# A change to a kernel

A Trainium2 kernel in raw Bass for eight cores. Each change is traced through the code before it is run; then its result is given, and at the end why.

## The inputs

From the reference program:

~~~python
D_MODEL = 1024
BATCH = 4
SEQ = 8192
DEPTH = 1
HEAD_DIM = D_MODEL // 16
N_ATTN_HEADS = 12
N_GMLP_GROUPS = 4
GMLP_DIM = HEAD_DIM
ATTN_WIDTH = N_ATTN_HEADS * HEAD_DIM
GMLP_WIDTH = N_GMLP_GROUPS * GMLP_DIM
MIX_WIDTH = ATTN_WIDTH + GMLP_WIDTH
IN_WIDTH = 3 * ATTN_WIDTH + 2 * GMLP_WIDTH
CHUNK = 128
BLOCK = 128
DILATED_PATTERNS = ((128, 1), (512, 4), (2048, 16))
D_FF = 4 * D_MODEL
EPS = 1e-6
def setup_inputs(seed: int = 0) -> dict:
    key = jax.random.key(seed)
    ks = jax.random.split(key, 16)
    f32 = jnp.float32
    nrm = lambda k, shape, scale: jax.random.normal(k, shape, f32) * scale
    G, C = N_GMLP_GROUPS, GMLP_DIM
    return {
        "x": nrm(ks[0], (BATCH, SEQ, D_MODEL), 1.0),
        "norm1_g": 1.0 + nrm(ks[1], (DEPTH, D_MODEL), 0.02),
        "w_in": nrm(ks[2], (DEPTH, D_MODEL, IN_WIDTH), D_MODEL ** -0.5),
        "sgu_ln_g": 1.0 + nrm(ks[3], (DEPTH, G, C), 0.02),
        "sgu_ln_b": nrm(ks[4], (DEPTH, G, C), 0.02),
        "sgu_w": nrm(ks[5], (DEPTH, G, CHUNK, CHUNK), CHUNK ** -0.5),
        "sgu_b": 1.0 + nrm(ks[6], (DEPTH, G, CHUNK), 0.02),
        "attn_out_g": 1.0 + nrm(ks[7], (DEPTH, ATTN_WIDTH), 0.02),
        "gmlp_out_g": 1.0 + nrm(ks[8], (DEPTH, GMLP_WIDTH), 0.02),
        "w_out": nrm(ks[9], (DEPTH, MIX_WIDTH, D_MODEL), MIX_WIDTH ** -0.5),
        "norm2_g": 1.0 + nrm(ks[10], (DEPTH, D_MODEL), 0.02),
        "w_ff1": nrm(ks[11], (DEPTH, D_MODEL, D_FF), D_MODEL ** -0.5),
        "w_ff2": nrm(ks[12], (DEPTH, D_FF, D_MODEL), D_FF ** -0.5),
        "final_norm_g": 1.0 + nrm(ks[13], (D_MODEL,), 0.02),
    }
~~~

## The kernel

This version passes the check below. Parts that the changes do not touch are left out, as marked.

~~~python
import math
import numpy as np
import concourse.bass as bass
import concourse.mybir as mybir
from concourse.bass_utils import run_bass_kernel_spmd
F32 = mybir.dt.float32
BF16 = mybir.dt.bfloat16
AF = mybir.ActivationFunctionType
ALU = mybir.AluOpType
AX = mybir.AxisListType
EPS = 1e-6
PATTERNS = (1, 4, 16)
# ... lines 13 to 44 left out
def ticks(keys, step=1):
    return {k: (i + 1) * step for i, k in enumerate(keys)}
def build_program():
    nc = bass.Bass("TRN2", target_bir_lowering=False)
    def din(name, shape):
        return nc.dram_tensor(name, shape, F32, kind="ExternalInput").ap()
# ... lines 51 to 58 left out
    w_ff1 = din("w_ff1", [8, 128, 8, 512])
    w_ff2 = din("w_ff2", [2, 8, 128, 4, 512])
# ... lines 61 to 72 left out
    w1s = nc.dram_tensor("w1s", [8, 128, 8, 512], BF16, kind="Internal").ap()
    w2s = nc.dram_tensor("w2s", [2, 8, 128, 4, 512], BF16, kind="Internal").ap()
# ... lines 75 to 205 left out
    ss_done, rs_done, xs_done, xtr_done = sem("ss_done"), sem("rs_done"), sem("xs_done"), sem("xtr_done")
    hnT_act, hnT_dve = sem("hnT_act"), sem("hnT_dve")
    wuz_in = sem("wuz_in")
    wk_in, wv_in = [sem("wk_in%d" % i) for i in range(6)], [sem("wv_in%d" % i) for i in range(2)]
    h_mm, h_act, h_dve = sem("h_mm"), sem("h_act"), sem("h_dve")
    khs_out = [sem("khs_out%d" % i) for i in range(2)]
    vrs_out = [sem("vrs_out%d" % i) for i in range(2)]
    wsT_done, rows_mm, rows_done, bb_done, ones1_done = sem("wsT_done"), sem("rows_mm"), sem("rows_done"), sem("bb_done"), sem("ones1_done")
    uz_mm, gelu_done = sem("uz_mm"), sem("gelu_done")
    zsq_done, msum_done, qsum_done, mean_done, m2_done = sem("zsq_done"), sem("msum_done"), sem("qsum_done"), sem("mean_done"), sem("m2_done")
    var_done, rsl_done, zsub_done, zn_done = sem("var_done"), sem("rsl_done"), sem("zsub_done"), sem("zn_done")
    mix_mm, lngm_done, addb_done = sem("mix_mm"), sem("lngm_done"), sem("addb_done")
    gmn_done, rg_done, gst_done = sem("gmn_done"), sem("rg_done"), sem("gst_done")
    gst_out = sem("gst_out")
    wqk_in = [sem("wqk_in%d" % i) for i in range(2)]
    wt_in = [sem("wt_in%d" % i) for i in range(2)]
    vones_done = sem("vones_done")
    w1s_out = [sem("w1s_out%d" % i) for i in range(8)]
    w2s_out = [sem("w2s_out%d" % i) for i in range(8)]
    kss_out = [sem("kss_out%d" % i) for i in range(2)]
    kh_in = [sem("kh_in%d" % i) for i in range(2)]
    v_in = [[sem("v_in%d_%d" % (i, j)) for j in range(5)] for i in range(2)]
    fill_mm, pj_done = sem("fill_mm"), sem("pj_done")
    qk_mm, exp_done, bias_done, pv_mm, acc_done = sem("qk_mm"), sem("exp_done"), sem("bias_done"), sem("pv_mm"), sem("acc_done")
    lnd_done, rec_done, attn_done = sem("lnd_done"), sem("rec_done"), sem("attn_done")
    att_out = sem("att_out")
    wof_in, wo_done = [sem("wof_in%d" % i) for i in range(2)], sem("wo_done")
    mixT_in = [sem("mixT_in%d" % i) for i in range(2)]
    g2_in, gf_in = sem("g2_in"), sem("gf_in")
    x_in = [sem("x_in%d" % i) for i in range(8)]
    sq_done, lnra_done, ra_done = sem("sq_done"), sem("lnra_done"), sem("ra_done")
    lnA_done, uz_done, lnv_done = sem("lnA_done"), sem("uz_done"), sem("lnv_done")
    lnrg_done, ln2_done, lnf_done = sem("lnrg_done"), sem("ln2_done"), sem("lnf_done")
    h1_done, ss2_done, r2_done, hn2_done, hn2T_done = sem("h1_done"), sem("ss2_done"), sem("r2_done"), sem("hn2_done"), sem("hn2T_done")
    W1_in = [sem("W1_in%d" % i) for i in range(NW1)]
    W2_in = [sem("W2_in%d" % i) for i in range(NW2)]
    ff1_mm, relu_done, aT_done, ff2_mm, h2_done = sem("ff1_mm"), sem("relu_done"), sem("aT_done"), sem("ff2_mm"), sem("h2_done")
    ssf_done, ssft_done, rf_done, ot_done = sem("ssf_done"), sem("ssft_done"), sem("rf_done"), sem("ot_done")
    out_sem = [sem("out_st%d" % i) for i in range(2)]
    def group(j):
        return j % 3, j // 3
    def x_dst(a):
        kind, r = group(a // 4)
        kb = r * 4 + a % 4
        if kind == 2:
            return hnTh[r % 2][:, :, a % 4 * 128:(a % 4 + 1) * 128]
        return (hnT0, hnT1)[kind][:, :, kb * 128:(kb + 1) * 128]
    def group_wait(eng, j):
        eng.wait_ge(hnT_act, 2 * j + 2)
# ... lines 255 to 265 stand in the diff
    def h_tiles(J):
        v = lambda j: [("v", j, r, half) for r in range(4) for half in range(2)]
        if 0 <= J - 1 < 12 and (J - 1) not in GG_IX:
            t = [("k", J - 1, m) for m in range(6)] + v(J - 1)
            return [t[0:4], t[4:7], t[7:11], t[11:14]]
        if J - 4 in GG_IX:
            return [v(J - 4)[2 * i:2 * i + 2] for i in range(4)]
        return [[], [], [], []]
    HT = [t for J in range(15) for ts in h_tiles(J) for t in ts]
    HT_IX = {k: i for i, k in enumerate(HT)}
    VG = [t[1] for t in HT if t[0] == "v" and t[2:] == (0, 0)]
    VG_IX = {j: i for i, j in enumerate(VG)}
    def h_left(eng, h):
        if h % 2 == 0:
            eng.wait_ge(h_act, h // 2 + 1)
        else:
            eng.wait_ge(h_dve, h // 2 + 1)
    def h_dst(eng, k, h):
        bank = 2 + h % 2
        if k[0] == "k":
            rnd, m = group(k[1])[1], k[2]
            if rnd >= 1:
                eng.wait_ge(khs_out[m // 3], 16 * rnd)
            return hst[m // 3][:, m % 3, :], ps[:, bank, :]
        g = VG_IX[k[1]]
        if g >= 2:
            eng.wait_ge(vrs_out[g % 2], 16 * (g // 2))
        return vst[g % 2][:, 3 * k[3]:3 * k[3] + 3, k[2], :], ps[:, bank, 0:384].rearrange("p (q c) -> p q c", c=128)
    UZ = []
    for J in range(16):
        if 0 <= J - 4 < 12 and (J - 4) in GG_IX:
            UZ.append(("gt", J - 4, 0))
        if 0 <= J - 1 < 12 and (J - 1) in GG_IX:
            UZ += [("uz", J - 1, i) for i in range(4)]
    UZ_IX = {k: i for i, k in enumerate(UZ)}
    UZ_N = ticks([k for k in UZ if k[0] == "uz"])
    def uz_left(eng, n):
        k = UZ[n]
        if k[0] == "uz":
            eng.wait_ge(uz_done, UZ_N[k])
        else:
            eng.wait_ge(gst_done, GG_IX[k[1]] + 1)
    SLOTS = [(P, k) for P in range(12) for k in range(24)]
    PJ = [(kk, t) for t in range(4) for kk in (1, 0)]
    NF = 8
    def prologue_items(T, q):
        items = []
        b, half = divmod(q, 2)
# ... lines 314 to 318 left out
    def slot_fill(P, k):
# ... lines 320 to 322 left out
        elif k % 3 == 0 and P < 11:
# ... lines 324 to 354 left out
    def fill_left(eng, k):
        if k[0] == "pj":
            eng.wait_ge(pj_done, PJ_N[k])
        elif k[0] == "sm":
            eng.wait_ge(lnra_done, k[1] + 1)
            eng.wait_ge(lnrg_done, k[1] + 1)
        elif k in H1_N:
            eng.wait_ge(h1_done, H1_N[k])
        elif k[0] == "th":
            eng.wait_ge(hn2T_done, TH_N[k])
        else:
            eng.wait_ge(relu_done, k[1] * 32 + k[2] + 1)
    def v_parts(Q):
        return 5 if PATTERNS[Q % 3] == 4 else 2
    V_IN = {(Q, i): 16 * len([R for R in range(Q % 2, Q + 1, 2) if i < v_parts(R)]) for Q in range(36) for i in range(v_parts(Q))}
    def w1_buf(n):
        return n % NW1
    W1_N = {n: 16 * (n // NW1 + 1) for n in range(64)}
    def f1_bank(f):
        return (4, 5, 0, 1, 2, 3)[f % 6]
    def f1_wait(eng, T, f):
        if (T, f) in F1_IX:
            eng.wait_ge(ff1_mm, F1_IX[(T, f)] + 1)
        else:
            eng.wait_ge(fill_mm, FILL_IX[("f1", T, f, 0)] + 1)
    def q_groups(d):
        if d == 1:
            return [[(0, 16 + 4 * g + j) for j in range(4)] for g in range(4)]
        if d == 4:
            return [[(r, 4 + j) for j in range(4)] for r in range(4)]
        return [[(4 * g + j, 1) for j in range(4)] for g in range(4)]
    def qk_tiles(d, u):
        (r, b), (r1, b1) = q_groups(d)[u // 2][2 * (u % 2):2 * (u % 2) + 2]
        if r1 == r:
            return [(r, b - 1, 0, b, 1), (r, b, 128, b, 2), (r, b1, 384, b1, 1)]
        return [(r, b - 1, 0, b, 1), (r, b, 128, b, 1), (r1, b1 - 1, 256, b1, 1), (r1, b1, 384, b1, 1)]
    def pv_tiles(d, u):
        (r, b), (r1, b1) = q_groups(d)[u // 2][2 * (u % 2):2 * (u % 2) + 2]
        if r1 == r:
            return [(r, b, 128, 0, 2, True, False), (r, b - 1, 0, 0, 1, False, True), (r, b1, 384, 1, 1, False, True)]
        return [(r, b - 1, 0, 0, 1, True, False), (r, b, 128, 0, 1, False, True),
                (r1, b1 - 1, 256, 1, 1, True, False), (r1, b1, 384, 1, 1, False, True)]
    def queries(t, d, r, b, n):
        if d == 1:
            return t[:, b * 128:(b + n) * 128]
        if d == 4:
            return t[:, b * 512:(b + n) * 512].rearrange("p (c r i) -> p r c i", r=4, i=8)[:, r, :, :]
        return t[:, :].rearrange("p (c r i) -> p r c i", r=16, i=8)[:, r, :, :]
# ... lines 403 to 408 stand in the diff
            kb = r * 4 + a % 4
            src = x_halo if kind == 2 else x_own
            row0 = kb * 128 + (2048 if kind == 1 else 0)
            if a >= 4:
                sp.wait_ge(ss_done, a - 3)
                sp.wait_ge(xs_done, a - 3)
            sp.dma_start(out=xt[a % 4][:], in_=src[row0:row0 + 128, :]).then_inc(xt_in[a % 4], 16)
        def store_k(rnd, i):
            for m in range(3 * i, 3 * i + 3):
                h_left(sp, HT_IX[("k", 3 * rnd + 2, m)])
            sp.dma_start(out=khs[:, rnd, 3 * i:3 * i + 3, :], in_=hst[i][:]).then_inc(khs_out[i], 16)
        def store_v(j):
            h_left(sp, HT_IX[("v", j, 3, 0)])
            h_left(sp, HT_IX[("v", j, 3, 1)])
            kind, r = group(j)
            row0 = r * 512 + (2048, 4096, 0)[kind]
            sp.dma_start(out=vrs[:, row0:row0 + 512, :].rearrange("q (n r) c -> n q (r c)", r=4),
                         in_=vst[VG_IX[j] % 2][:].rearrange("n q r c -> n q (r c)")).then_inc(vrs_out[VG_IX[j] % 2], 16)
        def store_gate(j):
            G = GG_IX[j]
            sp.wait_ge(gst_done, G + 1)
            sp.dma_start(out=mixs[row_tile(j), :, 6:8, :], in_=gst[:]).then_inc(gst_out, 16)
        sp.dma_start(out=g1bc[:], in_=g1_d).then_inc(g1_in, 16)
        for a in range(4):
            load_x_tile(a)
        for i, (dst, src) in enumerate(((wsf, ws_d), (tri, tri_d), (lng, lng_d), (lnb, lnb_d), (bsT, bs_d))):
            sp.dma_start(out=dst[:], in_=src).then_inc(gconst_in[i], 16)
        sp.dma_start(out=hm[:], in_=hmask_d).then_inc(hm_in, 16)
        sp.dma_start(out=gcol[:], in_=gcol_d).then_inc(gcol_in, 16)
        for J in range(16):
            for i in range(4):
                n = J * 4 + i
                if n + 4 < 48:
                    load_x_tile(n + 4)
                if i >= 2 and J in (3, 6, 9, 12):
                    store_k(J // 3 - 1, i - 2)
                if i == 0 and 1 <= J < 15:
                    j = J - 2 if J - 2 in VG_IX and J - 2 not in GG_IX else J - 5
                    if j in VG_IX:
                        store_v(j)
                if i == 2 and J - 4 in GG_IX:
                    store_gate(J - 4)
        def load_k(P):
            s, p = divmod(P, 6)
            if s == 0:
                src = khs[:, :, p, :]
            else:
                sp.wait_ge(kss_out[P % 2], 48)
                src = kss[p].rearrange("q (t n) -> q t n", n=512)
            sp.dma_start(out=kT[P % 2][:, 0:2048].rearrange("p (t n) -> p t n", n=512), in_=src).then_inc(kh_in[P % 2], 16)
        def load_v(Q):
# ... lines 460 to 469 left out
            elif d == 1:
# ... lines 471 to 481 left out
        def issue_w1(T, g):
            n = T * 8 + g
            if n < 8:
                sp.wait_ge(w1s_out[g], 16)
            if n >= NW1:
                f1_wait(sp, (n - NW1) // 8, (n - NW1) % 8 * 4 + 3)
            sp.dma_start(out=W1b[w1_buf(n)][:], in_=w1s[g]).then_inc(W1_in[w1_buf(n)], 16)
        def issue_w2(T, u):
            n = T * 16 + u
            h, g = units2[u]
            if n < 16:
                sp.wait_ge(w2s_out[g], 16 * (h + 1))
            if n >= NW2:
                sp.wait_ge(ff2_mm, (n - NW2 + 1) * 4)
            sp.dma_start(out=W2b[n % NW2][:], in_=w2s[h, g]).then_inc(W2_in[n % NW2], 16)
# ... lines 497 to 506 left out
        sp.wait_ge(ss_done, 48)
# ... lines 508 to 514 left out
        for P in range(12):
# ... lines 516 to 595 left out
        sp.wait_ge(out_sem[1], 256)
    def pool_program(gp):
        def z_center(j):
            G = GG_IX[j]
            zv = guz[group(j)[0]][:, :, 256:512].rearrange("p b (g c) -> p b g c", c=64)
            gp.wait_ge(mean_done, G + 1)
            gp.wait_ge(zsq_done, G + 1)
            gp.tensor_tensor(out=zv, in0=zv, in1=mean[:, G % 2, :].rearrange("p (b g) -> p b g", g=4).unsqueeze(3).broadcast_to([128, 4, 4, 64]),
                             op=ALU.subtract).then_inc(zsub_done, 1)
        def gate_shift(j):
            G = GG_IX[j]
            gp.wait_ge(lngm_done, G + 1)
            if G == 0:
                gp.wait_ge(bb_done, 4)
            gp.tensor_tensor(out=mb[:], in0=mb[:], in1=bb[:, :].unsqueeze(1).broadcast_to([128, 4, 256]), op=ALU.add).then_inc(addb_done, 1)
        def gate(j):
            G = GG_IX[j]
            gp.wait_ge(addb_done, G + 1)
            if G >= 1:
                gp.wait_ge(uz_mm, UZ_IX[("gt", GG[G - 1], 0)] + 1)
            gp.tensor_tensor(out=gmn[:], in0=mb[:], in1=guz[group(j)[0]][:, :, 0:256], op=ALU.mult).then_inc(gmn_done, 1)
        def load_weights(P):
            if P >= 2:
                gp.wait_ge(fill_mm, FILL_IX[("pj", P - 2, 0, 3)] + 1)
            gp.dma_start(out=wqk[P % 2][:], in_=w_qk[P % 6]).then_inc(wqk_in[P % 2], 16)
        def load_bias(P):
            if P >= 2:
                gp.wait_ge(bias_done, (P - 1) * 24)
            p = P % 6
            gp.dma_start(out=wt[P % 2][:], in_=wtab_d[:, 2 * p:2 * p + 2]).then_inc(wt_in[P % 2], 16)
        def square_attn(T):
            gp.wait_ge(mixT_in[T % 2], 16 * (T // 2 + 1))
            if T > 0:
                gp.wait_ge(fill_mm, FILL_IX[("sm", T - 1, 0, 0)] + 1)
            gp.tensor_tensor(out=sq[:], in0=mixT[T % 2][:], in1=mixT[T % 2][:], op=ALU.mult).then_inc(sq_done, 1)
        def square_relu(T, f):
            n = T * 32 + f
            if T > 0 and f == 0:
                gp.wait_ge(ff2_mm, T * 64)
            gp.wait_ge(relu_done, n + 1)
            gp.tensor_tensor(out=aT[:, f, :], in0=rl[n % 2][:], in1=rl[n % 2][:], op=ALU.mult).then_inc(aT_done, 1)
        gp.dma_start(out=ident[:], in_=ident_d).then_inc(ident_in, 16)
        gp.memset(ones1[:], 1.0).then_inc(ones1_done, 1)
        gp.wait_ge(ss_done, 1)
        gp.dma_start(out=wuz[:], in_=w_uz).then_inc(wuz_in, 16)
        for p in range(6):
            gp.wait_ge(ss_done, 5 + p)
            gp.dma_start(out=wk[:, p], in_=w_qk[p, :, 1]).then_inc(wk_in[p], 16)
# ... lines 644 to 661 stand in the diff
            gp.tensor_copy(out=v_ones(i, 0), in_=hm[:, :].unsqueeze(1).broadcast_to([128, 17, 64])).then_inc(vones_done, 1)
            gp.memset(v_ones(i, 1), 1.0).then_inc(vones_done, 1)
        gp.wait_ge(xs_done, 48)
        gp.wait_ge(ss_done, 48)
        load_bias(0)
        gp.wait_ge(hm_in, 16)
        mask_ones(0)
        for i in range(2):
            gp.wait_ge(khs_out[i], 64)
        load_bias(1)
        for i in range(2):
            gp.wait_ge(vrs_out[i], 96)
        mask_ones(1)
        for P in range(12):
            if 1 <= P < 11:
                load_weights(P + 1)
                load_bias(P + 1)
# ... lines 679 to 694 stand in the diff
            if P == 9:
                square_attn(0)
            if P == 11:
                square_attn(1)
        for T in range(8):
            for f in range(32):
                square_relu(T, f)
            if T + 2 < 8:
                square_attn(T + 2)
    def pe_program(pe):
        def transpose_x(a):
            pe.wait_ge(xs_done, a + 1)
            if a == 0:
                pe.wait_ge(ident_in, 16)
            if a >= 2:
                if a % 2 == 0:
                    pe.wait_ge(hnT_act, a // 2)
                else:
                    pe.wait_ge(hnT_dve, a // 2)
            for c in range(8):
                i = pe.transpose(psB[:, 6 + a % 2, c * 128:(c + 1) * 128], xs[a % 3][:, c * 128:(c + 1) * 128], ident[:])
            i.then_inc(xtr_done, 1)
        def row_sums():
            pe.wait_ge(wsT_done, 1)
            pe.wait_ge(ones1_done, 1)
            for g in range(4):
                m = pe.matmul(ps[:, 0, g:g + 1], lhsT=wsT[:, g, :], rhs=ones1[:], start=True, stop=True)
            m.then_inc(rows_mm, 1)
        def uz(j, i):
            kind, r = group(j)
            n = UZ_IX[("uz", j, i)]
            if i == 0:
                group_wait(pe, j)
                if n == 0:
                    pe.wait_ge(wuz_in, 16)
            if n >= 2:
                uz_left(pe, n - 2)
            src = (hnT0, hnT1)[kind]
            kb = r * 4 + i
            for c in range(8):
                m = pe.matmul(ps[:, 4 + n % 2, :], lhsT=src[:, c, kb * 128:(kb + 1) * 128], rhs=wuz[:, c, :], start=c == 0, stop=c == 7)
            m.then_inc(uz_mm, 1)
        def h_tile(k):
            h = HT_IX[k]
            j = k[1]
            kind, r = group(j)
            if k[0] == "k" and k[2] == 0:
                group_wait(pe, j)
# ... lines 743 to 757 left out
        def mix(j):
            G = GG_IX[j]
            pe.wait_ge(zn_done, G + 1)
            if G > 0:
                pe.wait_ge(lngm_done, G)
            else:
                pe.wait_ge(rows_done, 1)
            for b in range(2):
                for g in range(4):
                    m = pe.matmul(ps[:, b, :].rearrange("p (b c) -> p b c", c=256)[:, :, g * 64:(g + 1) * 64], lhsT=wsT[:, g, :],
                                  rhs=zn[:, 2 * b:2 * b + 2, g * 64:(g + 1) * 64], start=True, stop=True)
            m.then_inc(mix_mm, 1)
        def transpose_g(j):
            G = GG_IX[j]
# ... lines 772 to 779 left out
        def fill(k):
# ... lines 781 to 796 left out
            elif k[0] == "sm":
# ... lines 798 to 803 left out
            elif k[0] in ("oa", "og"):
# ... lines 805 to 813 left out
            elif k[0] == "th":
# ... lines 815 to 857 left out
        def pv(P, pi, u):
            d = PATTERNS[pi]
            U = unit_ix(P, pi, u)
            pe.wait_ge(bias_done, U + 1)
# ... lines 862 to 864 left out
                    pe.wait_ge(v_in[Q % 2][i], V_IN[(Q, i)])
                if P == 0 and pi < 2:
                    pe.wait_ge(vones_done, 2 * pi + 2)
                if P == 6 and pi < 2:
                    pe.wait_ge(vones_done, 5 + pi)
            if U < 2:
                uz_left(pe, len(UZ) - 1)
                uz_left(pe, len(UZ) - 2)
            if U >= 2:
                pe.wait_ge(acc_done, U - 1)
            vb = vaug[(P * 3 + pi) % 2]
            for hh in range(2):
                for r, kb, col, q, nq, first, last in pv_tiles(d, u):
                    o = q * 256 + hh * 128 if d == 16 else hh * 256 + q * 128
                    sec, x = v_place(d, r, kb)
                    x = x * 192 + 128 * (1 - hh)
                    m = pe.matmul(ps[:, 4 + U % 2, o:o + nq * 128], lhsT=vb[:, sec, x:x + 128],
                                  rhs=P2[U % 4][:, hh, col:col + 128 * nq], start=first, stop=last, skip_group_check=True)
            m.then_inc(pv_mm, 1)
        def ff1(T, f):
            if (T, f) in F1_MAIN[:6]:
                if f1_bank(f) in (4, 5):
                    pe.wait_ge(acc_done, 288)
                else:
                    pe.wait_ge(exp_done, 288)
            else:
                if f < 6 and f1_bank(f) < 4:
                    pe.wait_ge(h2_done, T * 8 - 4 + f1_bank(f) + 1)
                T0, f0 = F1_MAIN[F1_IX[(T, f)] - 6]
                pe.wait_ge(relu_done, T0 * 32 + f0 + 1)
            ff1_tile(T, f, f1_bank(f))
        def ff2(T, u):
            n = T * 16 + u
            h, g = units2[u]
            pe.wait_ge(W2_in[n % NW2], 16 * (n // NW2 + 1))
            if h == 0:
                pe.wait_ge(aT_done, T * 32 + (g + 1) * 4)
            for blk in range(4):
                if g == 0:
                    if h == 0:
                        pe.wait_ge(relu_done, T * 32 + 26 + blk + 1)
                    else:
                        pe.wait_ge(h2_done, T * 8 + blk + 1)
                for cc in range(4):
                    f = 4 * g + cc
                    m = pe.matmul(ps[:, blk, :], lhsT=aT[:, f, blk * 128:(blk + 1) * 128], rhs=W2b[n % NW2][:, cc, :],
                                  start=g == 0 and cc == 0, stop=g == 7 and cc == 3)
                m.then_inc(ff2_mm, 1)
# ... lines 913 to 924 stand in the diff
                    transpose_g(J - 4)
                if J - 1 in GG_IX:
                    uz(J - 1, i)
                for k in h_tiles(J)[i]:
                    h_tile(k)
        for k in PRE:
            fill(k)
        for u in range(3):
            qk(0, 0, u)
        for n, (P, k) in enumerate(SLOTS):
            if n + 3 < len(SLOTS):
                P1, k1 = SLOTS[n + 3]
                qk(P1, k1 // 8, k1 % 8)
            for it in slot_fill(P, k):
                fill(it)
            pv(P, k // 8, k % 8)
        for T in range(8):
            for f in range(NF if T == 0 else 0, 32):
                for it in mlp_fill(T, f):
                    fill(it)
                ff1(T, f)
            for u in range(16):
                ff2(T, u)
    def act_program(act):
        def norm_x(a):
            act.wait_ge(xt_in[a % 4], 16 * (a // 4 + 1))
            if a >= 1:
                act.wait_ge(ss_done, a)
            act.activation(out=junkx[:], in_=xt[a % 4][:], func=AF.Square, scale=1.0 / 32, accum_out=ssA[:, a:a + 1]).then_inc(ss_done, 1)
            act.wait_ge(ss_done, a + 1)
            act.activation(out=lnA[:, a:a + 1], in_=ssA[:, a:a + 1], func=AF.Ln, bias=EPS).then_inc(lnA_done, 1)
            act.wait_ge(lnA_done, a + 1)
            act.activation(out=rsA[:, a:a + 1], in_=lnA[:, a:a + 1], func=AF.Exp, scale=-0.5).then_inc(rs_done, 1)
        def evac_x(a):
            act.wait_ge(xtr_done, a + 1)
            act.copy(out=x_dst(a), in_=psB[:, 6 + a % 2, :].rearrange("p (c i) -> p c i", i=128)).then_inc(hnT_act, 1)
        def gelu(j):
            act.wait_ge(uz_done, 4 * GG_IX[j] + 4)
            gu = guz[group(j)[0]]
            act.activation(out=gu[:], in_=gu[:], func=AF.Gelu_apprx_tanh).then_inc(gelu_done, 1)
        def evac_h(k):
            h = HT_IX[k]
            act.wait_ge(h_mm, h + 1)
            dst, src = h_dst(act, k, h)
            act.copy(out=dst, in_=src).then_inc(h_act, 1)
        def z_square(j):
            G = GG_IX[j]
            act.wait_ge(gelu_done, G + 1)
            if G >= 1:
                act.wait_ge(qsum_done, G)
            act.activation(out=sqb[:], in_=guz[group(j)[0]][:, :, 256:512], func=AF.Square).then_inc(zsq_done, 1)
        def z_rs(j):
            G = GG_IX[j]
            c = G % 2
            act.wait_ge(var_done, G + 1)
            act.activation(out=lnv[:, c, :], in_=var[:, c, :], func=AF.Ln, bias=EPS).then_inc(lnv_done, 1)
            act.wait_ge(lnv_done, G + 1)
            act.activation(out=rsl[:, c, :], in_=lnv[:, c, :], func=AF.Exp, scale=-0.5).then_inc(rsl_done, 1)
        def evac_fill(k):
# ... lines 984 to 999 left out
            elif k[0] == "sm":
# ... lines 1001 to 1008 left out
            elif k[0] == "f1":
# ... lines 1010 to 1023 left out
            act.activation(out=den, in_=den, func=AF.Ln).then_inc(lnd_done, 1)
            act.wait_ge(lnd_done, n + 1)
            if n >= 2:
                act.wait_ge(attn_done, n - 1)
            act.activation(out=rec[nps, :], in_=den, func=AF.Exp, scale=-1.0).then_inc(rec_done, 1)
        def fold_gain(i):
            act.wait_ge(wof_in[i % 2], 16 * (i // 2 + 1))
            if i == 0:
                act.wait_ge(gcol_in, 16)
            act.activation(out=wo[:, i, :], in_=wof[i % 2][:], func=AF.Copy, scale=gcol[:, i:i + 1]).then_inc(wo_done, 1)
        def norm_h(T, b):
            n = T * 4 + b
            act.wait_ge(h1_done, H1_N[("og", T, b, 1)])
            if n >= 2:
                act.wait_ge(fill_mm, FILL_IX[("th", (n - 2) // 4, (n - 2) % 4, 0)] + 1)
            act.activation(out=hn2[b % 2][:], in_=h1[T % 2][:, b, :], func=AF.Square, scale=1.0 / 32, accum_out=ss2[:, n:n + 1]).then_inc(ss2_done, 1)
            act.wait_ge(ss2_done, n + 1)
            act.activation(out=lnt[:, 1, n:n + 1], in_=ss2[:, n:n + 1], func=AF.Ln, bias=EPS).then_inc(ln2_done, 1)
            act.wait_ge(ln2_done, n + 1)
            act.activation(out=r2[:, n:n + 1], in_=lnt[:, 1, n:n + 1], func=AF.Exp, scale=-0.5).then_inc(r2_done, 1)
        def norms_at(items):
            for k in items:
                if k[0] == "oa" and k[2] > 0 and k[3] == 0:
                    norm_h(k[1], k[2] - 1)
                if k[0] == "th" and k[2] == 2:
                    norm_h(k[1], 3)
        def relu(T, f, bk):
            n = T * 32 + f
            if (T, f) in F1_IX:
                act.wait_ge(ff1_mm, F1_IX[(T, f)] + 1)
            else:
                act.wait_ge(fill_mm, FILL_IX[("f1", T, f, 0)] + 1)
            if n >= 2:
                act.wait_ge(aT_done, n - 1)
            act.activation(out=rl[n % 2][:], in_=ps[:, bk, :], func=AF.Relu).then_inc(relu_done, 1)
        def final_sq(T, h, blk):
            n = T * 4 + blk
            act.wait_ge(h2_done, T * 8 + h * 4 + blk + 1)
            act.wait_ge(ssf_done, T * 8 + h * 4 + blk)
            act.activation(out=junkc[:], in_=h1[T % 2][:, blk, h * 512:(h + 1) * 512], func=AF.Square, scale=1.0 / 32,
                           accum_out=ssf[:, n, h:h + 1]).then_inc(ssf_done, 1)
        def final_rs(T, blk):
            n = T * 4 + blk
            act.wait_ge(ssft_done, n + 1)
            act.activation(out=lnt[:, 2, n:n + 1], in_=ssft[:, n:n + 1], func=AF.Ln, bias=EPS).then_inc(lnf_done, 1)
            act.wait_ge(lnf_done, n + 1)
            act.activation(out=rf[:, n:n + 1], in_=lnt[:, 2, n:n + 1], func=AF.Exp, scale=-0.5).then_inc(rf_done, 1)
        norm_x(0)
# ... lines 1072 to 1094 stand in the diff
        for k in PRE:
            evac_fill(k)
        for u in range(3):
            exp(0, 0, u)
        for n, (P, k) in enumerate(SLOTS):
            if n + 3 < len(SLOTS):
                P1, k1 = SLOTS[n + 3]
                exp(P1, k1 // 8, k1 % 8)
            items = slot_fill(P, k)
            for it in items:
                evac_fill(it)
            norms_at(items)
            if (P, k) in RECIP_AT:
                recip(P - 1, RECIP_AT[(P, k)] // 2, RECIP_AT[(P, k)] % 2)
            if P == 8 and k >= 8 and k % 2 == 0:
                fold_gain(k // 2 - 4)
        for T in range(8):
            for f in range(NF if T == 0 else 0, 32):
                items = mlp_fill(T, f)
                for it in items:
                    evac_fill(it)
                norms_at(items)
                relu(T, f, f1_bank(f))
                if T == 0 and f < NF + 4:
                    recip(11, f - NF, 0)
                    recip(11, f - NF, 1)
            for h in range(2):
                for blk in range(4):
                    final_sq(T, h, blk)
            for blk in range(4):
                final_rs(T, blk)
    def dve_program(v):
        def scale_x(a):
            if a == 0:
                v.wait_ge(g1_in, 16)
            v.wait_ge(rs_done, a + 1)
            if a >= 3:
                v.wait_ge(xtr_done, a - 2)
            v.scalar_tensor_tensor(out=xs[a % 3][:], in0=xt[a % 4][:], scalar=rsA[:, a:a + 1], in1=g1bc[:], op0=ALU.mult, op1=ALU.mult).then_inc(xs_done, 1)
        def evac_x(a):
            v.wait_ge(xtr_done, a + 1)
            v.tensor_copy(out=x_dst(a), in_=psB[:, 6 + a % 2, :].rearrange("p (c i) -> p c i", i=128)).then_inc(hnT_dve, 1)
        def evac_h(k):
            h = HT_IX[k]
            v.wait_ge(h_mm, h + 1)
            dst, src = h_dst(v, k, h)
            v.tensor_copy(out=dst, in_=src).then_inc(h_dve, 1)
        def evac_uz(j, i):
            G = GG_IX[j]
# ... lines 1144 to 1161 left out
        def z_stats(j):
            G = GG_IX[j]
            c = G % 2
            zv = guz[group(j)[0]][:, :, 256:512].rearrange("p b (g c) -> p b g c", c=64)
            v.wait_ge(gelu_done, G + 1)
            v.tensor_reduce(out=msum[:, c, :].rearrange("p (b g) -> p b g", g=4), in_=zv, axis=AX.X, op=ALU.add).then_inc(msum_done, 1)
            v.wait_ge(msum_done, G + 1)
            v.tensor_scalar(out=mean[:, c, :], in0=msum[:, c, :], scalar1=1.0 / 64, scalar2=None, op0=ALU.mult).then_inc(mean_done, 1)
            v.wait_ge(zsq_done, G + 1)
            v.tensor_reduce(out=qsum[:, c, :], in_=sqb[:].rearrange("p b (g c) -> p (b g) c", c=64), axis=AX.X, op=ALU.add).then_inc(qsum_done, 1)
            v.wait_ge(mean_done, G + 1)
            v.tensor_tensor(out=m2[:, c, :], in0=mean[:, c, :], in1=mean[:, c, :], op=ALU.mult).then_inc(m2_done, 1)
            v.wait_ge(m2_done, G + 1)
            v.wait_ge(qsum_done, G + 1)
            v.scalar_tensor_tensor(out=var[:, c, :], in0=qsum[:, c, :], scalar=1.0 / 64, in1=m2[:, c, :], op0=ALU.mult, op1=ALU.subtract).then_inc(var_done, 1)
        def z_scale(j):
            G = GG_IX[j]
            zv = guz[group(j)[0]][:, :, 256:512].rearrange("p b (g c) -> p b g c", c=64)
            v.wait_ge(zsub_done, G + 1)
            v.wait_ge(rsl_done, G + 1)
            if G >= 1:
                v.wait_ge(mix_mm, G)
            v.tensor_tensor(out=zn[:].rearrange("p b (g c) -> p b g c", c=64), in0=zv,
                            in1=rsl[:, G % 2, :].rearrange("p (b g) -> p b g", g=4).unsqueeze(3).broadcast_to([128, 4, 4, 64]), op=ALU.mult).then_inc(zn_done, 1)
        def mix_gain(j):
            G = GG_IX[j]
            v.wait_ge(mix_mm, G + 1)
            if G == 0:
                v.wait_ge(gconst_in[2], 16)
            else:
                v.wait_ge(gmn_done, G)
            v.tensor_tensor(out=mb[:], in0=ps[:, 0:2, :].rearrange("p k (b c) -> p (k b) c", c=256),
                            in1=lng[:, :].unsqueeze(1).broadcast_to([128, 4, 256]), op=ALU.mult).then_inc(lngm_done, 1)
        def evac_gate(j):
            G = GG_IX[j]
# ... lines 1197 to 1202 left out
        def evac_fill(k):
# ... lines 1204 to 1219 left out
            elif k[0] == "th":
# ... lines 1221 to 1235 left out
        def bias(P, pi, u):
# ... lines 1237 to 1242 left out
            v.tensor_tensor(out=pv4, in0=pv4, in1=wt[wb][:, :, pi, :].unsqueeze(2).broadcast_to([128, 2, 2, 256]), op=ALU.mult).then_inc(bias_done, 1)
        def accumulate(P, pi, u):
# ... lines 1245 to 1253 left out
            q = 2 * half
            if d == 1:
                dst = acc[P % 2][:, :, (4 * gi + q) * 128:(4 * gi + q + 2) * 128]
                src = ps[:, 4 + U % 2, :].rearrange("p (h n) -> p h n", h=2)
            elif d == 4:
                dst = acc[P % 2][:, :, q * 512:(q + 2) * 512].rearrange("p h (c r i) -> p h r c i", r=4, i=8)[:, :, gi, :, :]
                src = ps[:, 4 + U % 2, :].rearrange("p (h c i) -> p h c i", h=2, i=8)
            else:
                dst = acc[P % 2][:].rearrange("p h (c r i) -> p r (h c) i", r=16, i=8)[:, 4 * gi + q:4 * gi + q + 2, :, :]
                src = ps[:, 4 + U % 2, :].rearrange("p (q c i) -> p q c i", q=2, i=8)
            if pi == 0:
                v.tensor_copy(out=dst, in_=src).then_inc(acc_done, 1)
            else:
                v.tensor_tensor(out=dst, in0=dst, in1=src, op=ALU.add).then_inc(acc_done, 1)
        def scale_attn(P, ch, hh):
            if ch == 0 and hh == 0 and P >= 1:
                v.wait_ge(att_out, 16 * P)
            nps = slice(0, 64) if hh == 0 else slice(64, 128)
            v.wait_ge(rec_done, P * 8 + ch * 2 + hh + 1)
            v.tensor_tensor(out=att[nps, ch * 512:(ch + 1) * 512],
                            in0=acc[P % 2][nps, hh, ch * 512:(ch + 1) * 512], in1=rec[nps, :], op=ALU.mult).then_inc(attn_done, 1)
        def add_h2(T, h, blk):
            v.wait_ge(ff2_mm, T * 64 + h * 32 + 28 + blk + 1)
            hsl = h1[T % 2][:, blk, h * 512:(h + 1) * 512]
            v.tensor_tensor(out=hsl, in0=hsl, in1=ps[:, blk, :], op=ALU.add).then_inc(h2_done, 1)
        def final(T, blk):
            n = T * 4 + blk
            v.wait_ge(ssf_done, T * 8 + 4 + blk + 1)
            v.tensor_tensor(out=ssft[:, n:n + 1], in0=ssf[:, n, 0:1], in1=ssf[:, n, 1:2], op=ALU.add).then_inc(ssft_done, 1)
            if n == 0:
                v.wait_ge(gf_in, 16)
            if n >= 2:
                v.wait_ge(out_sem[n % 2], 16 * (n // 2))
            v.wait_ge(rf_done, n + 1)
            v.scalar_tensor_tensor(out=ot[n % 2][:], in0=h1[T % 2][:, blk, :], scalar=rf[:, n:n + 1], in1=gfbc[:], op0=ALU.mult, op1=ALU.mult).then_inc(ot_done, 1)
        scale_x(0)
        scale_x(1)
        for J in range(15):
            for i in range(4):
                n = J * 4 + i
                if n + 2 < 48:
                    scale_x(n + 2)
                if n < 48 and n % 2 == 1:
                    evac_x(n)
                if J - 1 in GG_IX:
                    evac_uz(J - 1, i)
                for k in h_tiles(J)[i]:
                    if HT_IX[k] % 2 == 1:
                        evac_h(k)
                if J == 1 and i == 0:
# ... lines 1304 to 1322 stand in the diff
            if n + 2 < len(SLOTS):
                P1, k1 = SLOTS[n + 2]
                bias(P1, k1 // 8, k1 % 8)
            items = slot_fill(P, k)
            for it in items:
                evac_fill(it)
            scales_at(items)
            if (P, k) in SCALE_AT:
                scale_attn(P - 1, SCALE_AT[(P, k)] // 2, SCALE_AT[(P, k)] % 2)
            accumulate(P, k // 8, k % 8)
        for T in range(8):
            for f in range(NF if T == 0 else 0, 32):
                items = mlp_fill(T, f)
                for it in items:
                    evac_fill(it)
                scales_at(items)
                if T == 0 and f < NF + 4:
                    scale_attn(11, f - NF, 0)
                    scale_attn(11, f - NF, 1)
                if T > 0 and f % 2 == 1 and f < 8:
                    final(T - 1, f // 2)
            for h in range(2):
                for blk in range(4):
                    add_h2(T, h, blk)
        for blk in range(4):
            final(7, blk)
    sp_program(nc.sync)
    pool_program(nc.gpsimd)
    pe_program(nc.tensor)
    act_program(nc.scalar)
    dve_program(nc.vector)
    return nc
_CACHE = {}
def _host_consts():
    if "c" not in _CACHE:
        _CACHE["c"] = dict(
            wtab=make_wtab(),
            tri=np.triu(np.ones((128, 128), dtype=np.float32)),
            ident=np.eye(128, dtype=np.float32),
        )
    return _CACHE["c"]
def kernel(x, norm1_g, w_in, sgu_ln_g, sgu_ln_b, sgu_w, sgu_b, attn_out_g, gmlp_out_g,
           w_out, norm2_g, w_ff1, w_ff2, final_norm_g):
    f = lambda a: np.ascontiguousarray(np.asarray(a, dtype=np.float32))
    x = f(x)
    consts = _host_consts()
    bc = lambda v, n: np.ascontiguousarray(np.broadcast_to(f(v).reshape(1, n), (128, n)))
    shared = dict(
# ... lines 1371 to 1374 left out
        w_ff1=np.ascontiguousarray(f(w_ff1)[0].reshape(8, 128, 8, 512).transpose(2, 1, 0, 3)),
        w_ff2=np.ascontiguousarray(f(w_ff2)[0].reshape(8, 4, 128, 2, 512).transpose(3, 0, 2, 1, 4)),
# ... lines 1377 to 1405 left out
~~~

## The check

Each version is built for the chip and then run in the instruction-level simulator with its race detector on. The run must end, and the outputs must be finite and agree with the reference within bounds. A version can fail by a data race, a semaphore race, a deadlock, NaN or inf, wrong values, a read of memory that it has not written, or a refusal by the build. The simulator fills memory that was never written with NaN and refuses most reads of bytes that still belong to an earlier tile.

## Change 1, to the kernel above

~~~diff
--- before.py
+++ after.py
@@ -255,11 +255,8 @@
         eng.wait_ge(hnT_dve, 2 * j + 2)
     GG = [j for j in range(12) if group(j)[0] < 2]
     GG_IX = {j: i for i, j in enumerate(GG)}
-    def gate_step(J):
-        if J >= 3 and J % 3 < 2:
-            j = J // 3 * 3 - 3
-            return J % 3, j, j + 1
-        return None, None, None
+    def gated(J):
+        return J - 2 if J - 2 in GG_IX else None
     def row_tile(j):
         kind, r = group(j)
         return kind * 4 + r
@@ -403,6 +400,7 @@
     def unit_ix(P, pi, u):
         return P * 24 + pi * 8 + u
     units2 = [(h, g) for h in range(2) for g in range(8)]
+    CASTS = [[2 * P, 2 * P + 1] for P in range(5)] + [[5 + P] for P in range(5, 11)] + [[]]
     def sp_program(sp):
         def load_x_tile(a):
             kind, r = group(a // 4)
@@ -644,18 +642,17 @@
         for i in range(2):
             gp.wait_ge(ss_done, 11 + 2 * i)
             gp.dma_start(out=wv[:, i], in_=w_v[i]).then_inc(wv_in[i], 16)
-        for J in range(3, 14):
-            step, ja, jb = gate_step(J)
+        for J in range(2, 13):
+            j = gated(J)
             if J in (8, 10):
                 load_weights(J // 2 - 4)
-            if step == 0:
-                z_center(ja)
-                z_center(jb)
-                gate_shift(ja)
-                gate(ja)
-            elif step == 1:
-                gate_shift(jb)
-                gate(jb)
+            if 4 <= J < 12:
+                gp.wait_ge(ss_done, 4 * J)
+                gp.dma_start(out=w1s[J - 4], in_=w_ff1[J - 4]).then_inc(w1s_out[J - 4], 16)
+            if j is not None:
+                z_center(j)
+                gate_shift(j)
+                gate(j)
         def v_ones(i, sec):
             return vaug[i][:, sec, :].rearrange("p (k m) -> p k m", m=64)[:, 0:49:3, :]
         def mask_ones(i):
@@ -679,16 +676,12 @@
             if P == 6:
                 gp.wait_ge(pv_mm, 144)
                 gp.memset(v_ones(1, 0), 1.0).then_inc(vones_done, 1)
-            if P < 8:
-                for i in range(3 * P, 3 * P + 3):
-                    gp.wait_ge(bias_done, P * 24 + 10 + 5 * (i % 3))
-                    if i < 8:
-                        gp.dma_start(out=w1s[i], in_=w_ff1[i]).then_inc(w1s_out[i], 16)
-                    else:
-                        h, g = units2[i - 8]
-                        if h == 1:
-                            gp.wait_ge(w2s_out[g], 16)
-                        gp.dma_start(out=w2s[h, g], in_=w_ff2[h, g]).then_inc(w2s_out[g], 16)
+            for i in CASTS[P]:
+                gp.wait_ge(bias_done, P * 24 + 14 + 5 * (i - CASTS[P][0]))
+                h, g = units2[i]
+                if h == 1:
+                    gp.wait_ge(w2s_out[g], 16)
+                gp.dma_start(out=w2s[h, g], in_=w_ff2[h, g]).then_inc(w2s_out[g], 16)
             if P == 5:
                 gp.wait_ge(pv_mm, 136)
                 gp.memset(v_ones(0, 0), 1.0).then_inc(vones_done, 1)
@@ -913,12 +906,9 @@
         for J in range(15):
             if J == 2:
                 row_sums()
-            step, ja, jb = gate_step(J)
-            if step == 1:
-                mix(jb)
             for i in range(4):
-                if step == 0 and i == 2:
-                    mix(ja)
+                if i == 3 and gated(J) is not None:
+                    mix(gated(J))
                 if J < 12:
                     transpose_x(J * 4 + i)
                 if i == 0 and J - 4 in GG_IX:
@@ -1072,23 +1062,19 @@
         norm_x(1)
         norm_x(2)
         for J in range(15):
-            step, ja, jb = gate_step(J)
+            j = gated(J)
             for i in range(4):
                 n = J * 4 + i
-                if step == 0 and i == 0:
-                    gelu(ja)
-                    gelu(jb)
+                if j is not None and i == 0:
+                    gelu(j)
                 if n + 3 < 48:
                     norm_x(n + 3)
                 if n < 48 and n % 2 == 0:
                     evac_x(n)
-                if step == 0 and i == 0:
-                    z_square(ja)
-                if step == 0 and i == 1:
-                    z_rs(ja)
-                    z_square(jb)
-                if step == 0 and i == 2:
-                    z_rs(jb)
+                if j is not None and i == 0:
+                    z_square(j)
+                if j is not None and i == 1:
+                    z_rs(j)
                 for k in h_tiles(J)[i]:
                     if HT_IX[k] % 2 == 0:
                         evac_h(k)
@@ -1304,19 +1290,15 @@
                     causal_weights()
                 if J == 2 and i == 3:
                     shift_row()
-                step, ja, jb = gate_step(J)
+                j = gated(J)
                 if i == 0 and J - 4 in GG_IX:
                     evac_gate(J - 4)
-                if step == 0 and i == 0:
-                    z_stats(ja)
-                if step == 0 and i == 1:
-                    z_scale(ja)
-                    z_stats(jb)
-                if step == 0 and i == 2:
-                    mix_gain(ja)
-                    z_scale(jb)
-                if step == 1 and i == 0:
-                    mix_gain(jb)
+                if j is not None and i == 0:
+                    z_stats(j)
+                if j is not None and i == 2:
+                    z_scale(j)
+                if j is not None and i == 3:
+                    mix_gain(j)
         bias(0, 0, 0)
         bias(0, 0, 1)
         for n, (P, k) in enumerate(SLOTS):
~~~

### Trace

1. The hunks, in order.
- Helpers: `gate_step(J)` becomes `gated(J)`, which returns J-2 when J-2 is in `GG`.
- `CASTS` is new: twelve lists of w2 cast indices, one per P.
- Pool, first loop: range 2 to 12 instead of 3 to 13. One gate tile per J, and eight `w1s` casts on `ss_done`, incrementing `w1s_out`.
- Pool, P loop: only the `w2s` casts remain, on `bias_done`, incrementing `w2s_out`.
- PE: one `mix(gated(J))` at i == 3, ahead of `transpose_x`; it uses PSUM banks 0 and 1.
- ACT: `gelu` and `z_square` at i 0, `z_rs` at i 1 (guz, sqb, lnv, rsl).
- DVE: `z_stats` at i 0, `z_scale` at i 2, `mix_gain` at i 3 (msum, mean, var, zn, mb).

2. `gated` by hand. `GG` is 0, 1, 3, 4, 6, 7, 9, 10. So J = 2, 3, 5, 6, 8, 9, 11, 12 give exactly those j in order, G = 0 to 7. All lie inside `range(15)` for PE, ACT and DVE and inside `range(2, 13)` for Pool. Each engine visits each gate tile once, and the G counts stay in step.

3. `CASTS`. P 0 to 4 give 0,1 to 8,9; the second part is `[5 + P]` for P 5 to 10, that is 10 to 15; then one empty list. There are twelve lists and sixteen indices. For i = 8 at P = 4, g = 0, h = 1: `gp.wait_ge(w2s_out[g], 16)` is met by i = 0's cast and orders the two increments. The bias thresholds are at most 19 of 24 within a P. `issue_w2` waits `16 * (h + 1)`, so the names and counts agree.

4. The `w1s` casts. `if 4 <= J < 12` gives indices 0 to 7, each after `gp.wait_ge(ss_done, 4 * J)`, from 16 to 44, below the final 48. The reader is `sp.wait_ge(w1s_out[g], 16)`. Each semaphore still has one DMA of 16. Nothing else is printed as reading `w1s`, so the move keeps its guard.

5. Can Pool reach the first gate tile? Before the loop it waits `ss_done` of at most 13. `norm_x(12)` is issued by ACT at J = 2, i = 1 (n = 9), before `z_rs(0)`. It needs x tile 12, whose load waits `ss_done` 9 and `xs_done` 9, both reached earlier. Then `z_center(0)` waits `mean_done` and `zsq_done`, which come from DVE and ACT at J = 2, i = 0. Pool gets through `z_center(0)` and stops in `gate_shift(0)` on `lngm_done` 1 and `bb_done` 4.

6. The inputs of the first mix. `gelu(0)` waits `uz_done` 4, from `evac_uz(0, 3)` in DVE's J = 1; PE's `uz(0, i)` runs in J = 1, so this is earlier work. `z_scale(0)` on DVE at J = 2, i = 2 waits `zsub_done` 1 and `rsl_done` 1; step 5 supplies the first and `z_rs(0)` at i = 1 the second. So `zn_done` reaches 1 and `pe.wait_ge(zn_done, G + 1)` is met.

7. The other wait in `mix(0)`: with G = 0 the code takes `pe.wait_ge(rows_done, 1)`. Who raises `rows_done`? `row_sums()` on PE at the start of J = 2 writes bank 0 and raises `rows_mm`; something must evacuate it. The body of `shift_row` is left out. However, ACT's printed one-time code has no such evacuation, Pool has no route to PSUM (the Trainium skill's PSUM page says GpSimd cannot touch it), and the name and position (`if J == 2 and i == 3: shift_row()`) fit. `causal_weights()` at J = 1, i = 0 cannot be the place: `row_sums` waits `wsT_done` from it and is issued in J = 2, after transposes that need later `scale_x` calls on the same DVE stream. So `rows_done` comes from `shift_row` on DVE at J = 2, i = 3.

8. What stands before `shift_row` on DVE at J = 2, i = 3? There n = 11. The printed order is `scale_x(13)`, then `if n < 48 and n % 2 == 1: evac_x(n)`, then `evac_uz(1, 3)`, then the h tiles, then `shift_row()`. `evac_x(11)` begins with `v.wait_ge(xtr_done, a + 1)`, that is `xtr_done >= 12`. `evac_uz(1, 3)` likewise consumes a product of the PE's `uz(1, 3)`.

9. Who raises `xtr_done` to 12? Only `transpose_x(11)` on PE, by `i.then_inc(xtr_done, 1)`, one per tile. PE's trip at J = 2, i = 3 is now:
- `if i == 3 and gated(J) is not None: mix(gated(J))`, with gated(2) = 0;
- then `if J < 12: transpose_x(J * 4 + i)`, which is `transpose_x(11)`;
- then `uz(1, 3)`.
So PE holds at `rows_done >= 1` with `xtr_done` at 11, while DVE holds at `xtr_done >= 12` with `shift_row` still behind it. The waits are in each engine's own instruction stream, so neither can pass its own.

10. Could another path break the cycle? ACT's `evac_x` handles even tiles only and raises no `rows_done`. An early `rows_done` would need an increment outside `shift_row`, which step 7 finds no room for. In the old code `mix(ja)` first came at J = 3, i = 2, a whole stretch after `shift_row` at J = 2, i = 3; the move to J = 2 removes that distance. The cycle depends on no timing.

11. Later trips, for completeness. At J = 3, `mix(1)` waits `lngm_done` 1, from `mix_gain(0)` at DVE J = 2, i = 3: earlier. At J = 5, `mix_gain(3)` waits `gmn_done` 2; Pool's `gate(1)` waits the `("gt", 0, 0)` transpose, issued by PE at J = 4, i = 0: earlier too. At J = 12, `mix(10)` waits `zn_done` 8, whose `z_scale` is at i = 2 of the same J, and `transpose_x` no longer runs. Only the first tile, with its `rows_done` wait, closes a loop.

12. Weighing. The cast moves and semaphore counts hold. The certain fault is the circular wait at J = 2, i = 3: PE in `mix(0)` on `rows_done`, DVE in `evac_x(11)` on `xtr_done`. The unseen body of `shift_row` leaves a little doubt, but its place after `evac_x` is printed. The forecast is a hang early in the run, before any output is written.

Verdict before the run: it deadlocks (chance of passing: 4 in 100).

### Result

The version deadlocked.

~~~text
DeadlockException: Deadlock detected!
simulate(): machine quiescent with 5 timeline(s) still parked — deadlock:
  Core 0: DVE waits for PE, PE waits for DVE.
  Core 0: DVE is stuck at I-19283 (EventSemaphore, just before kernel.py:1122): xtr_done (Sem116) is 11 and must be >= 12. PE I-2084 (Matmult, kernel.py:708) would add 1, but comes 18 instructions after I-2066, where PE is stuck; 36 more instructions would add to it.
  Core 0: PE is stuck at I-2066 (EventSemaphore, just before kernel.py:760): rows_done (Sem137) is 0 and must be >= 1. DVE I-19288 (TensorCopy, kernel.py:1141) would add 1, but comes 5 instructions after I-19283, where DVE is stuck.
  Core 0: PL is stuck at I-1166 (EventSemaphore, just before kernel.py:608): lngm_done (Sem152) is 0 and must be >= 1. DVE I-19298 (TensorTensor, kernel.py:1179) would add 1, but comes 15 instructions after I-19283, where DVE is stuck; 7 more instructions would add to it.
  Core 0: SP is stuck at I-202 (EventSemaphore, just before kernel.py:413): xs_done (Sem115) is 14 and must be >= 15. DVE I-19301 (TensorScalarPtr, kernel.py:1119) would add 1, but comes 18 instructions after I-19283, where DVE is stuck; 33 more instructions would add to it.
  Core 0: ACT is stuck at I-15766 (EventSemaphore, just before kernel.py:954): uz_done (Sem223) is 7 and must be >= 8. DVE I-19286 (TensorCopy, kernel.py:1134) would add 1, but comes 3 instructions after I-19283, where DVE is stuck; 24 more instructions would add to it.
~~~

## Trying a fix

Steps 7 to 9 found it: DVE I-19283 has `xtr_done` 11 of 12, PE I-2066 `rows_done` 0 of 1. A repair must raise `rows_done` before DVE needs `transpose_x(11)`. Calling `shift_row` one trip earlier does so and leaves every `mix` in its new place.

~~~diff
--- before.py
+++ after.py
@@ -1289,5 +1289,5 @@
                 if J == 1 and i == 0:
                     causal_weights()
-                if J == 2 and i == 3:
+                if J == 2 and i == 2:
                     shift_row()
                 j = gated(J)
~~~

`row_sums` opens PE's J = 2, so `rows_mm` needs nothing from `mix(0)`. `rows_done` then comes ahead of `evac_x(11)`, and `z_scale(0)` still follows in DVE's i = 2. No count or buffer changes. The left-out body of `shift_row` likely waits only for `rows_mm` and early constants. The first hang may hide a later fault, for example `square_attn(0)` now behind the cast at P = 9, but the printed waits of the other gate tiles close. Chance of passing: 87 in 100.

The patched version passed the check.

The run confirms that `rows_done` is raised inside `shift_row()`, a left-out body at which the try guessed; the patched version was not run on a chip. The patch cures the fault and gives up no part of the change. "A repair must raise `rows_done` before DVE needs `transpose_x(11)`" is too strong: `mix(gated(J))` could instead stand at the end of the i == 3 trip. The casts and the gate move passed together, not each alone.

## Why change 1 failed

The deciding rule comes from the code and the message: an increment issued behind a wait on one stream comes only after that wait is met, so two engines that each wait for an increment behind the other's wait never move. Before the change the first mix came at J = 3, i = 2, after `transpose_x(11)` had been issued, and that distance protected these lines. A chip would hang too (not run): the Trainium skill's page on hangs names an unsatisfiable set of semaphore waits as a cause.

The trace in hindsight. The forecast was right. Step 9 decided it, by placing `mix(0)` ahead of `transpose_x(11)` on PE; steps 7 and 8 supplied the other half of the ring, and their numbers recount. Step 7 rested on left-out lines: that `rows_done` is raised in `shift_row`, and that `wsT_done` comes from `causal_weights`, were inferred from names and placement. The message settles the first as far as a DVE TensorCopy five instructions past the stuck wait, and the repair confirms which helper. Steps 3, 4 and 11, which cleared the casts and the later tiles, are borne out in the simulator by the patched version, which keeps them.

To carry over. When a consumer is moved earlier on one engine, find the producer behind each wait that moves with it, a one-time wait of the first trip included, and check that no instruction ahead of that producer, on the producer's engine, waits, directly or through other engines, for work that the consumer's engine issues after the moved wait.
